# A change to a kernel

A Trainium2 kernel in Tile. Each change is traced through the code before it is run; then its result is given, and at the end why.

## The inputs

From the reference program:

~~~python
D_MODEL = 1024
BATCH = 1
SEQ = 512
DEPTH = 1
D_MIX = 2 * D_MODEL
D_ML = D_MIX // 2
N_ML_HEADS = 4
ML_HEAD_DIM = D_ML // N_ML_HEADS
QK_CONV = 4
ML_CHUNK = 128
D_CV = D_MIX - D_ML
CV_KERNEL = 31
N_IN = 2 * D_ML + D_ML + D_ML + 2 * N_ML_HEADS + 2 * D_CV
D_FF = ((8 * D_MODEL // 3 + 127) // 128) * 128
FFN_KERNEL = 3
N_MOD = 6
EPS = 1e-6
DEPTH_2 = 2
CHUNK = 64
Q_BLOCK = 128
N_MIXERS = 2
FOX_HEADS = 16
FOX_HEAD_DIM = D_MODEL // FOX_HEADS
HGRN_EXPAND = 128
HGRN_HEADS = D_MODEL // HGRN_EXPAND
HGRN_HEAD_DIM = HGRN_EXPAND
D_FF_2 = -(-8 * D_MODEL // (3 * 256)) * 256
N_FOX = (DEPTH_2 + 1) // 2
N_HGRN = DEPTH_2 // 2
_drawn_inputs = setup_inputs
def setup_inputs(seed=0):
    out = dict(first_inputs(seed))
    for name, value in second_inputs(seed + 1).items():
        if name != "x":
            out[name + "_2"] = value
    return out
def setup_inputs(seed=0):
    import zlib
    import numpy as np
    out = dict(_drawn_inputs(seed))
    spreads = {}
    factors = {'qk_conv_b': 8.0,
     'igate_b': 200.0,
     'cv_ln_b': 4.023,
     'ffn_conv_b': 3.252,
     'hgrn_gnorm_2': 133.042}
    for name, (base, spread) in spreads.items():
        noise = np.random.default_rng([zlib.crc32(name.encode()), seed]).standard_normal(out[name].shape)
        drawn = base * np.exp(spread * noise) if base else spread * noise
        out[name] = __import__('jax').numpy.asarray(drawn.astype(out[name].dtype))
    for name, factor in factors.items():
        out[name] = (out[name] * factor).astype(out[name].dtype)
    return out
~~~

## The kernel

This version passes the check below. Parts that the changes do not touch are left out, as marked.

~~~python
from contextlib import contextmanager
import numpy as np
import concourse.bass as bass
import concourse.tile as tile
from concourse import mybir
from concourse.masks import make_identity
F32 = mybir.dt.float32
F32R = mybir.dt.float32r
U8 = mybir.dt.uint8
AF = mybir.ActivationFunctionType
ALU = mybir.AluOpType
PSUM = bass.MemoryType.PSUM
T = 512
HALVES = (slice(0, 256), slice(256, 512))
# ... lines 15 to 20 left out
FOXH = 16
# ... lines 22 to 28 left out
PCOL = {}
# ... lines 30 to 45 left out
        blk = w[:, start + g * 256:start + (g + 1) * 256].reshape(2, 4, 128, 256)
# ... lines 47 to 50 left out
def layout(inp):
    g = {k: np.asarray(v) for k, v in inp.items()}
    out = {}
    out["xT"] = np.ascontiguousarray(g["x"][0].reshape(T, KB, 128).transpose(2, 1, 0)).reshape(128, KB * T)
# ... lines 55 to 84 left out
    def ffn(tag, up, down, first, second):
        out["up" + tag] = units(up, [s for j in range(FFB) for s in (first + 128 * j, second + 128 * j)])
        for i, (c0, n) in enumerate(CHUNKS):
            out["dn%s%d" % (tag, i)] = units(down[c0 * 128:(c0 + n) * 128], seq(0, 8))
    ffn("a", g["ffn_up"][0], g["ffn_down"][0], FFB * 128, 0)
    for i, tag in enumerate("bc"):
        ffn(tag, g["ffn_w_in_2"][i], g["ffn_w_out_2"][i], 0, FFB * 128)
    w = g["fox_w_in_2"][0]
    out["wff"] = np.ascontiguousarray(w[:, 3072:].reshape(KB, 128, FOXH).transpose(1, 0, 2)).reshape(128, 8 * FOXH)
# ... lines 94 to 102 left out
class Weights:
# ... lines 104 to 109 left out
    def load(self, upto):
        k = self.k
        while len(self.raw) < min(upto, len(self.src)):
            n, u = self.src[len(self.raw)]
            ap = k.A[n]
            t = k.wp.tile([128, 1024], F32, name="w", tag="w", bufs=k.bufs["w"])[:, 0:ap.shape[2]]
            k.nc.sync.dma_start(t, ap[u])
            self.raw.append(t)
    def split(self, upto):
        k, nc = self.k, self.k.nc
        while self.done < min(upto, len(self.src)):
# ... lines 121 to 123 left out
            wh = k.wp.tile([128, 1024], F32R, name="wh", tag="wh", bufs=k.bufs["wh"])[:, 0:size]
            nc.scalar.copy(wh, raw)
            wl = k.wp.tile([128, 1024], F32R, name="wl", tag="wl", bufs=k.bufs["wl"])[:, 0:size]
            k.V.tensor_sub(wl, raw, wh.bitcast(F32))
            self.ready.append((wh, wl))
# ... lines 129 to 140 left out
    def take(self, n=128, ahead=2, load=True):
# ... lines 142 to 146 left out
        wh, wl = self.ready.pop(0)
        return v(wh), v(wl)
class Blocks:
    def __init__(self, tiles):
        self.tiles = tiles
    def __getitem__(self, at):
        return self.tiles[at[1] // 4][:, at[1] % 4 * 128:at[1] % 4 * 128 + 128]
class Out:
    def __init__(self, k):
        self.k, self.y, self.last = k, [None] * KB, {}
        self.ss = k.blk("ss")
    def square(self, m, hf):
        k = self.k
        c = slice(0, T) if hf is None else HALVES[hf]
        k.square_acc(self.ss[:, c], self.y[m][:, c], m == 0)
    def r(self, hf):
        return self.k.rms(self.ss[:, HALVES[hf]], D)
class Norm:
    def __init__(self, k, g, gn, name=None):
        self.k, self.g, self.gn, self.name = k, g, gn, name
        self.U, self.rb, self.n, self.done = [], {}, [0, 0], set()
        self.ss, self.last, self.box = None, {}, {"r": {}}
    def chain(self, out, hf):
# ... lines 170 to 174 left out
        self.rb[hf] = k.bcast(r)
# ... lines 176 to 184 left out
    def block(self, j, hf):
        k, nc, c = self.k, self.k.nc, HALVES[hf]
        x, s = k.X[j][:, c], self.gn[:, j:j + 1]
        k.residual(x, self.out.y[j][:, c], self.rb[hf], self.g[:, j:j + 1])
        if len(self.U) <= j:
            self.U.append((k.blk("U", F32R), k.blk("U", F32R)))
        hi, lo = self.U[j][0][:, c], self.U[j][1][:, c]
        nc.scalar.activation(hi, x, AF.Copy, scale=s)
        k.V.scalar_tensor_tensor(lo, x, s, hi.bitcast(F32), op0=ALU.mult, op1=ALU.subtract)
        if self.ss is None:
            self.ss = k.blk("ss")
        k.square_acc(self.ss[:, c], x, j == 0)
    def pre(self, hf):
        k, c = self.k, HALVES[hf]
        yield
        r = self.box["r"][hf] = k.rms(self.ss[:, c], D)
        yield
        if "rb" not in self.box:
            self.box["rb"] = k.blk("rb")
        k.nc.scalar.copy(self.box["rb"][:, c], k.bcast(r))
        self.done.add(hf)
    def get(self, kb, hf):
        k = self.k
        while hf not in self.rb:
# ... lines 209 to 211 left out
    def finish(self):
        while len(self.done) < 2:
            self.k.slot()
        if self.name:
            self.k.dump(self.name, self.k.X)
class ModNorm:
    box = None
    def __init__(self, k, g, gain, shift):
        self.k, self.g, self.gain, self.shift = k, g, gain, shift
        self.U, self.rb, self.n, self.ss = [], {}, [0, 0], None
    def chain(self, out, hf):
# ... lines 223 to 226 left out
        rb = k.bcast(r)
        if self.ss is None:
            self.ss = k.blk("ss")
        for j in range(KB):
            x = k.X[j][:, c]
            k.residual(x, out.y[j][:, c], rb, self.g[:, j:j + 1])
            if j == KB - 1:
                last = k.tmp(shape=[128, 256])
                k.nc.scalar.activation(last, x, AF.Square)
            else:
                k.square_acc(self.ss[:, c], x, j == 0)
            yield
        for _ in range(3):
            yield
        r = k.rms(self.ss[:, c], D, [last])
        yield
        rb = k.tmp(shape=[128, 256])
        k.nc.scalar.copy(rb, k.bcast(r))
        self.rb[hf] = rb
    def get(self, kb, hf):
        k, c = self.k, HALVES[hf]
        while hf not in self.rb:
            k.slot()
        while self.n[hf] < min(kb + 2, KB):
            j = self.n[hf]
            t = k.tmp(shape=[128, 256])
            k.V.tensor_mul(t, k.X[j][:, c], self.rb[hf])
            if len(self.U) <= j:
                self.U.append((k.blk("U", F32R), k.blk("U", F32R)))
            hi, lo = self.U[j][0][:, c], self.U[j][1][:, c]
            for o in (hi, t):
                k.nc.scalar.activation(o, t, AF.Identity, scale=self.gain[:, j:j + 1], bias=self.shift[:, j:j + 1])
            k.V.tensor_sub(lo, t, hi.bitcast(F32))
            self.n[hf] += 1
        return self.U[kb]
    def finish(self):
        self.k.dump("x1", self.k.X)
class Final:
    def __init__(self, k, g):
        self.k, self.g = k, g
    def chain(self, out, hf):
# ... lines 268 to 271 left out
        rb = k.bcast(r)
        o = k.out.rearrange("p (k t) -> p k t", k=KB)
        for j in range(KB):
            x = k.X[j][:, c]
            k.residual(x, out.y[j][:, c], rb, self.g[:, j:j + 1])
# ... lines 277 to 279 left out
class Kernel:
# ... lines 281 to 283 left out
        self.V, self.PE = self.nc.vector, self.nc.tensor
        self.load_ahead = 5
        self.posts, self.sides = [], []
        self.waiting = []
# ... lines 288 to 291 left out
    def blk(self, tag, dt=F32, shape=None):
        return self.bp.tile(shape or [128, T], dt, name=tag, tag=tag, bufs=self.bufs[tag])
    def tmp(self, dt=F32, shape=None):
        return self.blk("t", dt, shape)
    def mm(self, shape=None):
        return self.pp.tile(shape or [128, T], F32, name="mm", tag="mm", bufs=4)
    def ax(self, shape=None):
        return self.pp.tile(shape or [128, T], F32, name="ax", tag="ax", bufs=4)
    def small(self, shape, dt=F32, tag="sm", bufs=6):
        return self.sp.tile(shape, dt, name=tag, tag=tag, bufs=bufs)
    def const(self, shape, name, dt=F32):
        return self.cp.tile(shape, dt, name=name, tag=name)
    def p(self, name, i=0, n=1):
        o, _ = PCOL[name]
# ... lines 306 to 323 left out
    def fill(self, gen, late=1000000):
        p = self.tc.cur_priority
        self.tc.cur_priority = p + late
        for _ in gen:
# ... lines 328 to 339 left out
    def mm3(self, ps, lhs, rhs, start, stop):
        (lh, ll), (rh, rl) = lhs, rhs
        mm = self.PE.matmul
        mm(ps, lh, rh, start=start, stop=False)
        mm(ps, lh, rl, start=False, stop=False)
        mm(ps, ll, rh, start=False, stop=stop)
    def unit(self, U, evac, lag=1):
        wh, wl = self.W.take()
        ps = self.mm()
        kb = wh.shape[1]
        for k in range(kb):
            self.mm3(ps, (wh[:, k], wl[:, k]), U[k], k == 0, k == kb - 1)
# ... lines 352 to 355 left out
    def unit_tok(self, U, evac, lag=1, ax=0):
        ws = [self.W.take(256), self.W.take(256)]
        mm = self.PE.matmul
        for tb in range(4):
            ts = slice(tb * 128, (tb + 1) * 128)
            ps = (self.ax if tb < ax else self.mm)([128, 256])
            for k in range(KB):
                wh, wl = ws[k // 4]
                lh, ll = U[k][0][:, ts], U[k][1][:, ts]
                mm(ps, lh, wh[:, k % 4], start=k == 0, stop=False)
                mm(ps, lh, wl[:, k % 4], start=False, stop=False)
                mm(ps, ll, wh[:, k % 4], start=False, stop=k == 7)
# ... lines 368 to 371 left out
    def group(self, n, get, evacs, kb=KB, ahead=1):
        ws = [self.W.take(ahead=n - 1 + ahead if i == 0 else 0, load=i == 0) for i in range(n)]
        pss = [self.mm() for _ in range(n)]
        for k in range(kb):
            U = get(k)
            for (wh, wl), ps in zip(ws, pss):
                self.mm3(ps, (wh[:, k], wl[:, k]), U, k == 0, k == kb - 1)
            if k == kb - 1:
                for ps, ev in zip(pss, evacs):
                    self.post(lambda ps=ps, ev=ev: ev(ps), 0)
            self.slot()
    def group_halves(self, norm, evacs, extra=None, tag="Q"):
        n = len(evacs)
        ws = [self.W.take(ahead=(5 if n == 4 else 3) if i == 0 else 0, load=i == 0) for i in range(4)]
        ws += [self.W.take_blocks(tag) for _ in range(4, n)]
        pss = [self.mm() if i < 4 else self.ax() for i in range(n)]
        for hf, c in enumerate(HALVES):
# ... lines 389 to 393 left out
            for e, (k, i) in enumerate(sorted(((k, i) for k in range(KB) for i in range(n)), key=key)):
                U = norm.get(k, hf)
# ... lines 396 to 403 left out
        for ps, ev in zip(pss, evacs):
            self.post(lambda ps=ps, ev=ev: ev(ps), 0)
        self.slot()
    def tail(self, F, out, evac, nxt, done=4):
        kb, n = len(F), KB - done
        ws = [self.W.take(ahead=n - 1 if i == 0 else 0, load=i == 0) for i in range(n)]
        pss = [self.mm() for _ in range(n)]
        for hf, c in enumerate(HALVES):
            for i, ((wh, wl), ps) in enumerate(zip(ws, pss)):
                for k in range(kb):
                    self.mm3(ps[:, c], (wh[:, k], wl[:, k]), (F[k][0][:, c], F[k][1][:, c]), k == 0, k == kb - 1)
# ... lines 415 to 419 left out
    def tail_all(self, get, out, evac, nxt):
        ws = [self.W.take(ahead=3 if i == 0 else 0, load=i == 0) for i in range(4)]
        F = []
        for hf, c in enumerate(HALVES):
            pss = {}
            def run(i, k):
                (wh, wl), U = ws[i], F[k]
                self.mm3(pss[i][:, c], (wh[:, k], wl[:, k]), (U[0][:, c], U[1][:, c]), k == 0, k == KB - 1)
# ... lines 428 to 430 left out
            if hf == 0:
                for i in range(4):
                    pss[i] = self.mm()
# ... lines 434 to 441 left out
            for i in todo:
                if hf == 0:
                    ws.append(self.W.take_blocks("H"))
                pss[i] = self.mm()
# ... lines 446 to 452 left out
    def col_sums(self, ps, ss, more=()):
        src, n = [ss, *more], ps.shape[1]
        for i, a in enumerate(src):
# ... lines 456 to 462 left out
    def bcast(self, r):
        n = r.shape[1]
        ps = self.ax([128, n * 128])
        for tb in range(n):
            self.PE.transpose(ps[:, tb * 128:(tb + 1) * 128], r[:, tb:tb + 1].to_broadcast([128, 128]), self.ident)
        return ps
    def rms(self, ss, n, more=()):
        tbs = ss.shape[1] // 128
        ps = self.ax([128, tbs, 128])
        self.col_sums(ps, ss, more)
        v = self.small([128, tbs], tag="v")
        self.V.tensor_scalar(v, ps[:, :, 0], 1.0 / n, EPS, op0=ALU.mult, op1=ALU.add)
        return self.rpow(v)
    def square_acc(self, ss, src, first):
        nc = self.nc
        if first:
            nc.scalar.activation(ss, src, AF.Square)
        else:
            sq = self.tmp(shape=list(src.shape))
            nc.scalar.activation(sq, src, AF.Square)
            self.V.tensor_add(ss, ss, sq)
    def hilo(self, src, tag, tag2=None):
        nc = self.nc
        hi, lo = self.blk(tag, F32R), self.blk(tag2 or tag, F32R)
        nc.scalar.copy(hi, src)
        self.V.tensor_sub(lo, src, hi.bitcast(F32))
        return hi, lo
    def setup(self):
        nc = self.nc
        self.par = self.const([128, NP_], "par")
        nc.sync.dma_start(self.par, self.A["par"])
        self.ident = self.const([128, 128], "ident")
        make_identity(nc, self.ident)
        self.identr = self.const([128, 128], "identr", F32R)
        self.V.tensor_copy(self.identr, self.ident)
        self.ones = self.const([128, 128], "ones")
        self.V.memset(self.ones, 1.0)
        self.sel4 = self.const([128, 1], "sel4")
# ... lines 501 to 503 left out
        self.neghalf = self.const([128, 16], "neghalf")
        self.V.memset(self.neghalf, -0.5)
    def load_x(self):
        X = []
        src = self.A["xT"].rearrange("p (k t) -> p k t", k=KB)
        for k in range(KB):
            t = self.blk("X")
            self.nc.sync.dma_start(t, src[:, k])
            X.append(t)
        return X
    def rows_hilo(self, src, tag):
        n = src.shape[0]
        hi, lo = self.blk(tag, F32R, [n, T]), self.blk(tag, F32R, [n, T])
        self.nc.scalar.copy(hi, src)
        self.V.tensor_sub(lo, src, hi.bitcast(F32))
        return hi, lo
    def row_bcast(self, rows, h):
        hi, lo = rows
        n = hi.shape[0]
        ps = self.ax()
        sel = self.identr[0:n, h:h + 1].to_broadcast([n, 128])
        self.PE.matmul(ps, sel, hi, start=True, stop=False)
        self.PE.matmul(ps, sel, lo, start=False, stop=True)
        return ps
    def ada_load(self, j):
        raw = [self.blk("H") for _ in range(4)]
# ... lines 530 to 532 left out
    def gemv(self, get, n):
        ps = self.ax([128, n])
        for k in range(KB):
            o = k % 4 * 32
            self.PE.matmul(ps[o:o + 32], self.cs[:, k:k + 1].to_broadcast([128, 32]), get(k), start=k < 4, stop=k >= 4)
        s = self.tmp(shape=[128, n])
        self.nc.scalar.copy(s, ps)
        return s
    def to_cols(self, s):
        n = s.shape[1] // 128
        ps = self.ax([128, n, 128])
        for i in range(n):
            self.PE.matmul(ps[:, i], s[:, i * 128:(i + 1) * 128], self.sel4.to_broadcast([128, 128]), start=i == 0, stop=i == n - 1)
# ... lines 546 to 567 left out
    def start(self):
        nc = self.nc
        wg = self.blk("wg", shape=[128, 64])
        nc.sync.dma_start(wg, self.A["wgate"])
        X = self.load_x()
# ... lines 573 to 576 left out
        half_c = self.const([128, 8], "half_c")
        self.V.tensor_scalar(half_c, self.p("c", 0, 8), 0.5, None, op0=ALU.mult)
        th = self.const([128, 8], "thc")
        nc.scalar.activation(th, half_c, AF.Tanh)
        self.cs = self.const([128, 8], "cs")
        self.V.scalar_tensor_tensor(self.cs, th, 1.0, half_c, op0=ALU.add, op1=ALU.mult)
# ... lines 583 to 585 left out
        wgh, wgl = self.blk("wgs", F32R, [128, 8, 8]), self.blk("wgs", F32R, [128, 8, 8])
        wgv = wg.rearrange("p (k n) -> p k n", n=8)
        nc.scalar.copy(wgh, wgv)
        self.V.tensor_sub(wgl, wgv, wgh.bitcast(F32))
        rows, ms, U = {}, {}, []
        def sums(j):
            if j < KB:
                rows[j] = self.gemv(lambda k: raws[j][k // 2][:, k % 2 * 256:k % 2 * 256 + 256], 256)
        def gain(j):
            ps = self.to_cols(rows.pop(j))
# ... lines 596 to 600 left out
        def mod(j):
            m, gp = ms[j]
            t, hi = self.tmp(), self.blk("U", F32R)
            nc.scalar.activation(hi, X[j], AF.Identity, scale=gp, bias=m[:, 0:1])
            nc.scalar.activation(t, X[j], AF.Identity, scale=gp, bias=m[:, 0:1])
            ms[j] = t, hi
        def low(j):
            t, hi = ms.pop(j)
            lo = self.blk("U", F32R)
            self.V.tensor_sub(lo, t, hi.bitcast(F32))
            U.append((hi, lo))
        def norm(j):
            if j < KB:
                self.V.tensor_mul(X[j], X[j], rb)
        ss = [self.blk("ss"), self.blk("ss"), self.tmp()]
        for k in range(KB):
            self.square_acc(ss[(k + 1) // 4], X[k], k in (0, 3, 7))
        r = self.rms(ss[0], D, ss[1:])
        rb = self.tmp()
        sums(0)
        nc.scalar.copy(rb, self.bcast(r))
# ... lines 622 to 630 left out
        gates = self.ax([8, T])
        pss = [self.mm() for _ in range(4)] + [self.ax() for _ in range(2)]
        done = [0] * 6
        for s in range(KB):
# ... lines 635 to 641 left out
            elif 1 < s < 5:
                ws.append(self.W.take_blocks("G" if s == 2 else "Y"))
# ... lines 644 to 647 left out
            def run(part):
                for i, k in part:
                    wh, wl = ws[i]
                    self.mm3(pss[i], (wh[:, k], wl[:, k]), U[k], k == 0, k == KB - 1)
# ... lines 652 to 662 left out
            half = len(todo) // 2
            run(todo[:half])
            nextu(2)
            sums(s + 2)
            run(todo[half:])
            nextu(3)
        return U, gates, pss
    def first(self):
# ... lines 671 to 673 left out
        G, Y = [], []
        cvw = self.p("cv_dw_w", 0, 248)
        th_ = {}
        def ev_gt(j):
            def f(ps):
                th_[j] = self.tmp()
                nc.scalar.activation(th_[j], ps, AF.Tanh, scale=0.5)
            return f
        def conv(j):
            y = self.blk("Y")
            nc.scalar.activation(y, G[j], AF.Identity, scale=cvw[:, 240 + j:241 + j], bias=self.p("cv_dw_b", j))
            yield
            for s in range(1, CVK):
                w = (30 - s) * 8 + j
                self.V.scalar_tensor_tensor(y[:, s:], G[j][:, :T - s], cvw[:, w:w + 1], y[:, s:],
                                            op0=ALU.mult, op1=ALU.add)
                yield
            Y.append(y)
            if j == 1:
                ysum.append(self.blk("ss"))
                self.V.tensor_add(ysum[0], Y[0], Y[1])
# ... lines 695 to 697 left out
        mod = self.const([128, 32], "mod")
        fins = []
        def ev_a(j):
            def f(ps):
                g = self.blk("G")
                self.V.scalar_tensor_tensor(g, th_.pop(j), 1.0, ps, op0=ALU.add, op1=ALU.mult)
                G.append(g)
                self.fill(conv(j))
            return f
        for ps, ev in zip(pss, [ev_gt(0), ev_a(0), ev_gt(1), ev_a(1), ev_gt(2), ev_a(2)]):
# ... lines 708 to 710 left out
        for j in range(3, 8):
            self.unit(U, ev_gt(j))
            self.unit(U, ev_a(j))
            if j in (4, 6):
                fins.append(self.ada_part(mod, j // 2 - 2, "H", "H"))
        V = [[self.blk("X") for _ in range(2)] for _ in range(4)]
        H = [None] * 8
        qk, tho = {}, {}
        def ev_qk(h, i):
            def f(ps):
                blk = (i // 2) * 8 + h * 2 + i % 2
                w = lambda j: self.p("qk_conv_w", j * 16 + blk)
                t = self.tmp()
                nc.scalar.activation(t, ps, AF.Identity, scale=w(3), bias=self.p("qk_conv_b", blk))
                for s in range(1, 4):
                    self.V.scalar_tensor_tensor(t[:, s:], ps[:, :T - s], w(3 - s), t[:, s:], op0=ALU.mult, op1=ALU.add)
                q = self.blk("Q")
# ... lines 728 to 730 left out
        def ev_o(i):
            def f(ps):
                tho[i] = self.blk("Q")
                nc.scalar.activation(tho[i], ps, AF.Tanh, scale=0.5)
            return f
        def ev_v(h):
            def f(tb, ps):
                nc.scalar.copy(V[tb][h // 2][:, (h % 2) * 256:(h % 2) * 256 + 256], ps)
            return f
        for h in range(NH):
# ... lines 741 to 745 left out
            self.side(self.ml_head(h, qk, V, tho, H))
# ... lines 747 to 749 left out
        X = self.X = self.load_x()
        def ev_h(n):
            def f(ps):
                mix.y[n] = self.blk("Q")
                nc.scalar.copy(mix.y[n], ps)
            return f
        def getH(k):
            while H[k] is None:
                self.slot()
            return H[k]
        yhl = []
        self.side(self.y_chain(Y, ysum[0], yhl))
# ... lines 762 to 771 left out
        gm = self.const([128, 8], "gm")
        gp2 = self.const([128, 8], "gp2")
        self.gm2 = self.const([128, 8], "gm2")
        nxt = ModNorm(self, gm, gp2, sh2)
        def ev_y(n, ps, hf):
            c = slice(0, T) if hf is None else HALVES[hf]
# ... lines 778 to 785 left out
        def modulation():
            for _ in range(5):
# ... lines 788 to 790 left out
            for _ in range(9):
# ... lines 792 to 800 left out
        def ada_g2(j):
            if j in (5, 7):
                fins.append(self.ada_part(mod, 4 + j // 2, "G", "Q"))
# ... lines 804 to 812 left out
    def gate_chain(self, ps):
        nc = self.nc
        g8 = self.blk("Q", shape=[8, T])
        self.V.tensor_scalar(g8, ps, self.p("gate_b")[0:8], None, op0=ALU.add)
        F = self.blk("Q", shape=[8, T])
# ... lines 818 to 820 left out
        selI = self.ident[0:8, 0:4]
        selF = self.const([8, 4], "selF")
        self.V.tensor_scalar(selF, self.ident[0:8, 4:8], -1.0, None, op0=ALU.mult)
        yield
        psA = self.ax([4, T])
        self.PE.matmul(psA, selI, g8, start=True, stop=False)
        self.PE.matmul(psA, selF, F, start=False, stop=True)
        psF = self.ax([4, T])
        self.PE.matmul(psF, self.ident[0:8, 4:8], F, start=True, stop=True)
        yield
        Ar = self.blk("Q", shape=[4, T])
        self.V.tensor_copy(Ar, psA)
        M = self.blk("Q", shape=[4, T])
        self.V.tensor_tensor_scan(M, Ar, Ar, 0.0, op0=ALU.max, op1=ALU.max)
        mt = self.blk("Q", shape=[4, T])
        self.V.tensor_add(mt, M, psF)
        negM = self.tmp(shape=[4, T])
        self.V.tensor_scalar(negM, M, -1.0, None, op0=ALU.mult)
        self.negM = self.rows_hilo(negM, "rb")
# ... lines 840 to 842 left out
        for tb in range(4):
            ts = slice(tb * 128, (tb + 1) * 128)
            self.PE.matmul(pc[:, 0, tb], Ar[:, ts], self.ident[0:4, 0:4], start=True, stop=True)
            self.PE.matmul(pc[:, 1, tb], mt[:, ts], self.ident[0:4, 0:4], start=True, stop=True)
        yield
        self.acol = self.const([128, 4, 4], "acol")
        self.V.tensor_copy(self.acol, pc[:, 0])
        self.em2 = self.const([128, 4, 4], "em2")
        nc.scalar.activation(self.em2, pc[:, 1], AF.Exp, scale=-2.0)
        self.dump("gates", [Ar, mt])
    def ml_head(self, h, qk, V, tho, H):
# ... lines 854 to 861 left out
        for sb in range(4):
            n = T - sb * 128
            e = self.tmp()
            nc.scalar.activation(e[:, :n], nb[:, sb * 128:], AF.Exp, bias=self.acol[:, sb, h:h + 1])
            nc.gpsimd.affine_select(out=e[:, 0:128], in_=e[:, 0:128], pattern=[[1, 128]],
                                    compare_op=ALU.is_ge, fill=0.0, base=0, channel_multiplier=-1)
            E.append(e)
        def scores(sb):
            n = T - sb * 128
# ... lines 871 to 875 left out
        def mul(sb, s):
            n = T - sb * 128
# ... lines 878 to 888 left out
        ds = self.tmp()
# ... lines 890 to 895 left out
        ssq = self.tmp()
        for e in range(2):
            ps = self.ax()
            c0 = (h % 2) * 256 + e * 128
            for sb in range(4):
                self.PE.matmul(ps[:, sb * 128:], V[sb][h // 2][:, c0:c0 + 128], E[sb][:, :T - sb * 128],
                               start=sb == 0, stop=sb == 3)
            num.append(ps)
            if e:
                yield
                sq = self.tmp()
# ... lines 907 to 918 left out
        self.V.tensor_scalar(d2, d2, EPS, None, op0=ALU.mult)
# ... lines 920 to 924 left out
        rb = self.bcast(r)
        yield
        rbs = self.tmp()
        nc.scalar.copy(rbs, rb)
        hn = []
        for e in range(2):
            t = self.tmp()
# ... lines 932 to 935 left out
        for e in range(2):
# ... lines 937 to 940 left out
            H[hb] = self.hilo(t, "H")
    def y_chain(self, Y, ys, out):
        nc = self.nc
        for _ in range(3):
# ... lines 945 to 947 left out
        vs = self.blk("ss")
        for j in range(8):
            yield
            self.V.scalar_tensor_tensor(Y[j], mu, -1.0 / D, Y[j], op0=ALU.mult, op1=ALU.add)
            if j < 7:
                self.square_acc(vs, Y[j], j == 0)
            else:
                sq = self.tmp()
                nc.scalar.activation(sq, Y[j], AF.Square)
# ... lines 957 to 959 left out
        rb = self.blk("rb")
        nc.scalar.copy(rb, self.bcast(r))
        for j in range(8):
            yield
            t = self.tmp()
            self.V.scalar_tensor_tensor(t, Y[j], self.p("cv_ln_g", j), rb, op0=ALU.mult, op1=ALU.mult)
            nc.scalar.activation(t, t, AF.Silu, bias=self.p("cv_ln_b", j))
            self.dump("y%d" % j, [t])
            out.append(self.hilo(t, "G", "Y"))
    def cum_logsig(self, out, x, n):
        nc = self.nc
        a = self.tmp(shape=[n, T])
# ... lines 972 to 976 left out
        b = self.tmp(shape=[n, T])
        self.V.scalar_tensor_tensor(b, x, 0.0, a, op0=ALU.min, op1=ALU.subtract)
        for tb in range(4):
            ts = slice(tb * 128, (tb + 1) * 128)
# ... lines 981 to 983 left out
    def residual(self, x, y, rb, g):
        t = self.tmp(shape=list(x.shape))
        self.V.tensor_mul(t, y, rb)
        self.V.scalar_tensor_tensor(x, t, g, x, op0=ALU.mult, op1=ALU.add)
    def ffn(self, norm, nxt, beside=lambda j: None):
# ... lines 989 to 993 left out
        def ev_g(j):
            def f(ps):
                s_[j] = s = self.tmp()
                if box is None:
                    t = self.ffn_conv(ps, FFB + j)
                else:
                    t = self.tmp()
                    self.V.tensor_mul(t, ps, box["rb"])
                nc.scalar.activation(s, t, AF.Silu)
                if box is not None:
                    self.V.tensor_mul(s, s, box["rb"])
            return f
        def ev_u(j, F):
            def f(ps):
# ... lines 1008 to 1010 left out
                F.append(self.hilo(s, "H"))
            return f
        def ev_d(ci, m, ps, hf=None):
            c = slice(0, T) if hf is None else HALVES[hf]
            if ci == 0:
                acc[m] = self.blk("Y")
                nc.scalar.copy(acc[m], ps)
# ... lines 1018 to 1021 left out
        for ci, (c0, n) in enumerate(CHUNKS):
            F = []
            js = list(range(c0, c0 + n))
            if ci == 0:
                m = 3
                self.group_halves(norm, [e for j in range(m) for e in (ev_g(j), ev_u(j, F))], tag="H" if box is None else "G")
# ... lines 1028 to 1035 left out
                return F[k]
            ev = lambda m: lambda ps, ci=ci: ev_d(ci, m, ps)
            self.group(2, getF, [ev(0), ev(1)], kb=n)
            last = ci == len(CHUNKS) - 1
            for m in range(2, 4 if last else 8):
                self.unit(F, ev(m))
            if last:
                self.tail(F, out, lambda m, ps, hf: ev_d(ci, m, ps, hf), nxt)
    def ffn_conv(self, ps, b):
        nc = self.nc
        t = self.tmp()
        w = lambda i: self.p("ffn_conv_w", i * 44 + b)
        nc.scalar.activation(t, ps, AF.Identity, scale=w(2), bias=self.p("ffn_conv_b", b))
        for s in (1, 2):
            self.V.scalar_tensor_tensor(t[:, s:], ps[:, :T - s], w(2 - s), t[:, s:], op0=ALU.mult, op1=ALU.add)
        return t
    def gains(self, layer, i):
        return self.p("norm_gains", (layer * 4 + i) * 8, 8)
    def proj_out(self, O, nxt):
        out = Out(self)
        def ev(m, ps, hf=None):
            c = slice(0, T) if hf is None else HALVES[hf]
            if out.y[m] is None:
                out.y[m] = self.blk("Y")
            self.nc.scalar.copy(out.y[m][:, c], ps[:, c])
            out.square(m, hf)
        def get(k):
            while O[k] is None:
                self.slot()
            return O[k]
        self.rate = 1.5
        self.group(3, get, [lambda ps, m=m: ev(m, ps) for m in range(3)])
        self.unit(O, lambda ps: ev(3, ps))
        self.drain()
        self.rate = 1.0
        self.tail(O, out, ev, nxt)
    def fox(self, norm, nxt):
        nc = self.nc
        U, box = norm.U, norm.box
        wfh, wfl = self.wf
        V = [[self.blk("G") for _ in range(2)] for _ in range(4)]
        qs, ks, O = {}, {}, [None] * 8
        fl = self.ax([FOXH, T])
        def extra(k, u, c):
            self.mm3(fl[:, c], (wfh[:, k], wfl[:, k]), u, k == 0, k == 7)
        half = lambda b: slice(b * 64, (b + 1) * 64)
        def ev_q(p):
# ... lines 1083 to 1102 stand in the diff
            def f(tb, ps):
                nc.scalar.activation(V[tb][g // 2][:, (g % 2) * 256:(g % 2) * 256 + 256], ps, AF.Copy,
                                     scale=box["r"][tb // 2][:, tb % 2:tb % 2 + 1])
            return f
        gate = self.fox_gate(fl, box)
        def first(ps):
            for _ in range(3):
                next(gate)
            ev_q(0)(ps)
        self.group_halves(norm, [first, ev_k(0), ev_q(1), ev_k(1)], extra=extra)
        self.maxside, self.rate = 2, 1.0
        self.side(gate)
        for p in range(8):
            if p % 2 == 0:
                self.unit_tok(U, ev_v(p // 2), ax=2 if p == 0 else 0)
            if p >= 2:
                self.unit(U, ev_q(p))
                self.unit(U, ev_k(p))
            self.side(self.fox_pair(p, qs, ks, V, O))
        self.proj_out(O, nxt)
    def fox_gate(self, ps, box):
        nc = self.nc
# ... lines 1125 to 1140 stand in the diff
        mm = self.PE.matmul
        while p not in ks or getattr(self, "C", None) is None:
# ... lines 1143 to 1150 stand in the diff
        sums = self.small([128, 2, 4], tag="sums")
        def logits(*tbs):
            L = [self.ax() for _ in range(2)]
            o, out = 0, []
            for tb in tbs:
                n = tb * 128
                out.append([L[b][:, o:o + n + 128] for b in range(2)])
                o += n + 128
            for tb, o in zip(tbs, out):
                for b in range(2):
# ... lines 1161 to 1176 stand in the diff
        L3 = logits(3)
        yield
        soft(3, L3[0])
        L2 = logits(2)
        yield
        soft(2, L2[0])
        L1 = logits(1, 0)
        yield
        soft(1, L1[0])
        soft(0, L1[1])
        rs = self.small([128, 2, 4], tag="rs")
        self.V.reciprocal(rs, sums)
        for tb in (3, 2, 0, 1):
            for b in range(2):
                self.V.tensor_scalar(pr[b][tb], pr[b][tb], rs[:, b, tb:tb + 1], None, op0=ALU.mult)
        yield
        yield
        def trans(bank, b, *tbs):
            o = 0
            for tb in tbs:
                for sb in range(tb + 1):
                    self.PE.transpose(bank[:, o:o + 128], pr[b][tb][:, sb * 128:(sb + 1) * 128], self.ident)
                    o += 128
            return bank
        T3 = [trans(self.ax(), b, 3) for b in range(2)]
        yield
        nc.scalar.copy(e3[0], T3[0])
        self.V.tensor_copy(e3[1], T3[1])
        T2 = [trans(self.ax(), b, 2, 0) for b in range(2)]
        yield
        nc.scalar.copy(e2[0], T2[0])
        self.V.tensor_copy(e2[1], T2[1])
        T1 = self.ax([128, 2, 256])
        for b in range(2):
            trans(T1[:, b], b, 1)
        yield
        nc.scalar.copy(e1, T1)
        yield
        po = self.ax()
        blocks = [(tb, sb) for tb in (3, 2, 0, 1) for sb in range(tb + 1)]
        for tb, sb in blocks:
            for b in range(2):
                h = 2 * p + b
                mm(po[b * 64:(b + 1) * 64, tb * 128:(tb + 1) * 128],
                   V[sb][h // 8][:, (h % 8) * 64:(h % 8 + 1) * 64], pr[b][tb][:, sb * 128:(sb + 1) * 128],
                   start=(tb, sb) == blocks[0], stop=(tb, sb) == blocks[-1])
        yield
        if self.dump_fn:
            t = self.tmp()
            nc.scalar.copy(t, po)
            self.dump("foxo%d" % p, [t])
        O[p] = self.hilo(po, "H")
    def lower_bound(self):
        nc = self.nc
        t = self.p("lb", 0, 24)
        row = lambda a, i: a[:, i * 8:(i + 1) * 8]
        mx = self.const([128, 8], "lbm")
        self.V.tensor_max(mx, row(t, 0), row(t, 1))
        self.V.tensor_max(mx, mx, row(t, 2))
        e = self.const([128, 24], "lbe")
        for i in range(3):
            self.V.tensor_sub(row(e, i), row(t, i), mx)
        nc.scalar.activation(e, e, AF.Exp)
        a = self.const([128, 8], "lba")
        self.V.tensor_add(a, row(e, 0), row(e, 1))
        s = self.const([128, 8], "lbs")
        self.V.tensor_add(s, a, row(e, 2))
        self.V.reciprocal(s, s)
        self.lb = self.const([128, 8], "lbv")
        self.V.tensor_mul(self.lb, a, s)
        self.oml = self.const([128, 8], "oml")
        self.V.tensor_scalar(self.oml, self.lb, -1.0, 1.0, op0=ALU.mult, op1=ALU.add)
    def level_masks(self):
        nc = self.nc
        m = self.const([128, 7, 64], "lmask", U8)
        for i, B in enumerate((64, 32, 16, 8, 4, 2, 1)):
            f = self.tmp(shape=[128, 64])
            nc.gpsimd.memset(f, 1.0)
            nn = 64 // B
            if nn > 1:
                v, pat = f.rearrange("p (n b) -> p n b", b=B), lambda s: [[s, nn], [0, B]]
            else:
                v, pat = f, lambda s: [[0, B]]
            nc.gpsimd.affine_select(out=v, in_=v, pattern=pat(-2 * B), compare_op=ALU.is_ge, fill=0.0,
                                    base=0, channel_multiplier=1)
            nc.gpsimd.affine_select(out=v, in_=v, pattern=pat(2 * B), compare_op=ALU.is_ge, fill=0.0,
                                    base=B - 1, channel_multiplier=-1)
            self.V.tensor_copy(m[:, i], f)
        self.lmask = m
    def fox_setup(self):
        nc = self.nc
        n = 8 * FOXH
        wf = self.blk("G", shape=[128, n])
        nc.sync.dma_start(wf, self.A["wff"])
        wfh, wfl = self.const([128, 8, FOXH], "wfh", F32R), self.const([128, 8, FOXH], "wfl", F32R)
        wfv = wf.rearrange("p (k n) -> p k n", n=FOXH)
# ... lines 1273 to 1288 stand in the diff
        Fs, qs, gs, O = {}, {}, {}, [None] * 8
        V = [[None] * 2 for _ in range(4)]
        def ev_f(h):
            def f(ps):
                t = self.tmp()
                self.V.tensor_mul(t, ps, box["rb"])
                nc.scalar.activation(t, t, AF.Sigmoid)
                f = self.blk("G")
                self.V.tensor_scalar(f, t, self.oml[:, h:h + 1], self.lb[:, h:h + 1], op0=ALU.mult, op1=ALU.add)
                Fs[h] = f
            return f
        def ev_q(h):
            def f(ps):
                q = self.blk("Q")
                self.V.tensor_mul(q, ps, box["rb"])
                qs[h] = q
            return f
        def ev_g(h):
            def f(ps):
                g = self.blk("Q")
                self.V.tensor_mul(g, ps, box["rb"])
                nc.scalar.activation(g, g, AF.Silu)
                gs[h] = g
            return f
        def ev_v(g):
            def f(tb, ps):
                if V[tb][g // 2] is None:
                    V[tb][g // 2] = self.blk("Y")
                nc.scalar.activation(V[tb][g // 2][:, (g % 2) * 256:(g % 2) * 256 + 256], ps, AF.Copy,
                                     scale=box["r"][tb // 2][:, tb % 2:tb % 2 + 1])
            return f
        self.group_halves(norm, [ev_f(h) for h in range(6)])
        for h in range(6, 8):
            self.unit(U, ev_f(h))
        self.maxside, self.rate = 3, 1.1
        for h in range(6):
            self.side(self.hgrn_head(h, Fs, qs, gs, V, O))
            self.unit(U, ev_q(h))
            self.unit(U, ev_g(h))
            if h % 2 == 0:
                self.unit_tok(U, ev_v(h // 2))
        for h in (6, 7):
            self.side(self.hgrn_head(h, Fs, qs, gs, V, O))
            self.unit(U, ev_q(h))
        self.unit_tok(U, ev_v(3))
        for h in (6, 7):
            self.unit(U, ev_g(h))
        self.proj_out(O, nxt)
    def hgrn_head(self, h, Fs, qs, gs, V, O):
# ... lines 1338 to 1340 left out
        kk, bl = Fs[h], self.blk("Q")
# ... lines 1342 to 1344 left out
        for tb in range(4):
            ts = slice(tb * 128, (tb + 1) * 128)
            self.V.tensor_tensor_scan(bl[:, ts], self.ones, bl[:, ts], 0.0, op0=ALU.mult, op1=ALU.add)
        while h not in qs:
            yield
        q = qs[h]
        mm = self.PE.matmul
        pd = self.ax()
        for i in range(4):
            ts = slice(i * 128, (i + 1) * 128)
            mm(pd[:, ts], kk[:, ts], q[:, ts], start=True, stop=True)
        Pd = self.tmp()
        i4 = lambda a: a.rearrange("p (i n) -> p i n", n=128)
        def factors(B):
            v = lambda a: a.rearrange("p (n two b) -> p n two b", two=2, b=B)
            nn = T // (2 * B)
            bm = v(bl)[:, :, 0, B - 1:B].to_broadcast([128, nn, B])
            W = self.tmp()
# ... lines 1363 to 1370 left out
        def prod(W):
            ps = self.ax()
            for i in range(4):
                ts = slice(i * 128, (i + 1) * 128)
                mm(ps[:, ts], W[:, ts], W[:, ts], start=True, stop=True)
            return ps
        def put(li, B, ps):
            half = lambda a: a.rearrange("p (i n two b) -> p i n two b", i=4, two=2, b=B)[:, :, :, 1]
            self.V.copy_predicated(half(Pd), self.lmask[:, li].rearrange("p (n b) -> p n b", b=B)[:, None]
                                           .to_broadcast([128, 4, 64 // B, B]), half(ps))
        Bs = (64, 32, 16, 8, 4, 2, 1)
        W = factors(Bs[0])
        yield
        self.V.tensor_tensor(i4(Pd), i4(pd), self.ident[:, None, :].to_broadcast([128, 4, 128]), op=ALU.mult)
        ps = None
        for li, B in enumerate(Bs):
# ... lines 1387 to 1392 left out
            W = Wn
# ... lines 1394 to 1396 left out
        EL, ER = self.tmp(), self.tmp()
# ... lines 1398 to 1401 left out
        nc.scalar.activation(et[:, 0:1], tot(1), AF.Exp)
        nc.scalar.activation(et[:, 1:2], tot(2), AF.Exp)
        put(6, 1, ps)
        yield
        self.V.tensor_mul(EL[:, 0:384], EL[:, 0:384], kk[:, 0:384])
        self.V.tensor_mul(ER[:, 0:384], ER[:, 0:384], q[:, 128:])
        self.V.tensor_scalar(tile_(EL, 3), tile_(EL, 0), et[:, 0:1], None, op0=ALU.mult)
        self.V.tensor_scalar(tile_(ER, 3), tile_(ER, 2), et[:, 1:2], None, op0=ALU.mult)
        yield
        po1 = self.ax([128, 2, 128])
        mm(po1[:, 0], tile_(EL, 0), tile_(ER, 0), start=True, stop=True)
        mm(po1[:, 1], tile_(EL, 2), tile_(ER, 2), start=True, stop=True)
        po2 = self.ax([128, 2, 256])
        for i, l in enumerate((3, 1)):
            for j, r in enumerate((1, 3)):
                mm(po2[:, i, j * 128:(j + 1) * 128], tile_(EL, l), tile_(ER, r), start=True, stop=True)
        yield
        P1 = EL[:, 0:256].rearrange("p (i n) -> p i n", i=2)
        nc.scalar.copy(P1, po1)
        P2 = ER.rearrange("p (i n) -> p i n", i=2)
        nc.scalar.copy(P2, po2)
        yield
        while V[3][h // 4] is None or h not in gs:
            yield
        po = self.ax()
        vs = lambda s: V[s][h // 4][:, (h % 4) * 128:(h % 4 + 1) * 128]
        for i in range(4):
            mm(tile_(po, i), vs(i), tile_(Pd, i), start=i == 0, stop=False)
        mm(tile_(po, 1), vs(0), P1[:, 0], start=False, stop=False)
        mm(tile_(po, 3), vs(2), P1[:, 1], start=False, stop=False)
        mm(po[:, 256:], vs(0), P2[:, 0], start=False, stop=False)
        mm(po[:, 256:], vs(1), P2[:, 1], start=False, stop=True)
        yield
        sq = self.tmp()
        nc.scalar.activation(sq, po, AF.Square)
        yield
        r = self.rms(sq, 128)
        yield
        rbo = self.bcast(r)
        yield
        rbs = self.tmp()
        nc.scalar.copy(rbs, rbo)
        o = self.tmp()
        self.V.scalar_tensor_tensor(o, po, self.p("gnorm"), rbs, op0=ALU.mult, op1=ALU.mult)
        self.V.tensor_mul(o, o, gs[h])
        self.dump("hgo%d" % h, [o])
# ... lines 1448 to 1454 stand in the diff
        for h in range(NH):
            names += some("wqk", 4 * h, 4 * h + 4) + some("wv", 2 * h, 2 * h + 2) + some("wo", 2 * h, 2 * h + 2)
        names += every("woh") + every("woy")
        def ffn(tag):
            out = []
            for i, (c0, n) in enumerate(CHUNKS):
                out += some("up" + tag, 2 * c0, 2 * (c0 + n)) + every("dn%s%d" % (tag, i))
            return out
        names += ffn("a") + some("wfqk", 0, 4)
        for p in range(8):
            if p % 2 == 0:
                names += some("wfv", p, p + 2)
            if p >= 2:
                names += some("wfqk", 2 * p, 2 * p + 2)
        names += every("wfo") + ffn("b") + every("whf")
        for h in range(6):
            names += some("whqg", 2 * h, 2 * h + 2)
            if h % 2 == 0:
                names += some("whv", h, h + 2)
        names += some("whqg", 12, 13) + some("whqg", 14, 15) + some("whv", 6, 8) + some("whqg", 13, 14) + some("whqg", 15, 16)
        names += every("who") + ffn("c")
        with tc.tile_pool(name="cp", bufs=1) as self.cp, tc.tile_pool(name="sp", bufs=8) as self.sp, \
                tc.tile_pool(name="bp", bufs=1) as self.bp, tc.tile_pool(name="wp", bufs=1) as self.wp, \
                tc.tile_pool(name="pp", bufs=1, space=PSUM) as self.pp, tc.manual_schedule(engines={mybir.EngineType.PE, mybir.EngineType.SP}):
            self.W = Weights(self, names)
            self.setup()
            norm, beside = self.first()
            nxt = Norm(self, self.gm2, self.gains(0, 0), "x2")
            self.ffn(norm, nxt, beside)
            if self.stop == 1:
                return
            norm, nxt = nxt, Norm(self, self.gains(0, 1), self.gains(0, 2), "xmid0")
            self.fox(norm, nxt)
            if self.stop == 2:
                return
            norm, nxt = nxt, Norm(self, self.gains(0, 3), self.gains(1, 0), "xend0")
            self.ffn(norm, nxt)
            if self.stop == 3:
                return
            norm, nxt = nxt, Norm(self, self.gains(1, 1), self.gains(1, 2), "xmid1")
            self.hgrn(norm, nxt)
            if self.stop == 4:
                return
            norm, nxt = nxt, Final(self, self.gains(1, 3))
            self.ffn(norm, nxt)
            self.drain()
def kernel(**inputs):
# ... lines 1502 to 1508 stand in the diff
        Kernel(tc, A, out).run()
    r = run_bass_kernel_spmd(nc, [{"in_" + n: a for n, a in arrays.items()}], core_ids=[0])
    y = np.asarray(r.results[0]["out_0_dram"]).reshape(128, KB, T)
    return np.ascontiguousarray(y.transpose(2, 1, 0)).reshape(1, T, D)
~~~

## The check

Each version is built for the chip and then run in the instruction-level simulator with its race detector on. The run must end, and the outputs must be finite and agree with the reference within bounds. A version can fail by a data race, a semaphore race, a deadlock, NaN or inf, wrong values, a read of memory that it has not written, or a refusal by the build. The simulator fills memory that was never written with NaN and refuses most reads of bytes that still belong to an earlier tile. Tile gives a tile its slot at its first write; tiles of one tag take their slots in the order in which the code first writes them, while other ready work may be reordered; a deadlock over slots is found when the kernel is built.

## Change 1, to the kernel above

~~~diff
--- before.py
+++ after.py
@@ -1083,20 +1083,23 @@
             def f(ps):
                 v = self.blk("Q")
                 self.V.scalar_tensor_tensor(v, ps, -0.125, box["rb"], op0=ALU.mult, op1=ALU.mult)
-                qs[p] = [self.blk("Y", F32R) for _ in range(2)]
-                for b, q in enumerate(qs[p]):
+                qs[p] = [self.blk("Y", F32R) for _ in range(2)], [self.blk("Z", F32R) for _ in range(2)]
+                for b, (q, q2) in enumerate(zip(*qs[p])):
+                    nc.gpsimd.memset(q2[half(1 - b)].bitcast(F32), 1.0)
                     nc.scalar.copy(q[half(b)], v[half(b)])
                     self.V.tensor_sub(q[half(1 - b)], v[half(b)], q[half(b)].bitcast(F32))
+                    nc.scalar.copy(q2[half(b)], q[half(b)].bitcast(F32))
             return f
         def ev_k(p):
             def f(ps):
                 v = self.blk("Q")
                 self.V.tensor_mul(v, ps, box["rb"])
-                hi, lo = [self.blk("Y", F32R) for _ in range(2)], self.blk("Q", F32R)
-                for b, k in enumerate(hi):
+                hi, lo = [self.blk("Y", F32R) for _ in range(2)], [self.blk("Z", F32R) for _ in range(2)]
+                for b, (k, k2) in enumerate(zip(hi, lo)):
+                    nc.gpsimd.memset(k2[half(1 - b)].bitcast(F32), 0.0)
                     nc.scalar.copy(k[half(b)], v[half(b)])
                     nc.scalar.copy(k[half(1 - b)], v[half(b)])
-                    self.V.tensor_sub(lo[half(b)], v[half(b)], k[half(b)].bitcast(F32))
+                    self.V.tensor_sub(k2[half(b)], v[half(b)], k[half(b)].bitcast(F32))
                 ks[p] = hi, lo
             return f
         def ev_v(g):
@@ -1125,16 +1128,13 @@
         fl = self.tmp(shape=[FOXH, T])
         self.V.tensor_mul(fl, ps, box["rb"][0:FOXH])
         self.V.tensor_scalar(fl, fl, self.p("fox_b")[0:FOXH], None, op0=ALU.add)
-        Z = self.tmp(shape=[64, T])
-        self.V.memset(Z, 0.0)
-        C = Z[0:FOXH]
+        C = self.tmp(shape=[FOXH, T])
         yield
         yield from self.cum_logsig(C, fl, FOXH)
         yield
-        rows = self.blk("Q", F32R)
-        for o in (0, 64):
-            nc.scalar.copy(rows[o:o + 64], Z)
-            self.V.tensor_sub(rows[o + 32:o + 32 + FOXH], C, rows[0:FOXH].bitcast(F32))
+        rows = self.blk("rb", F32R, [64, T])
+        nc.scalar.copy(rows[0:FOXH], C)
+        self.V.tensor_sub(rows[32:32 + FOXH], C, rows[0:FOXH].bitcast(F32))
         self.C = rows
     def fox_pair(self, p, qs, ks, V, O):
         nc = self.nc
@@ -1143,8 +1143,12 @@
             yield
         for _ in range(4 if p == 0 else 2):
             yield
-        q, (k, kl) = qs[p], ks[p]
-        sel = [self.selc[b * 64:b * 64 + 64, 2 * p + b:2 * p + b + 1].to_broadcast([64, 128]) for b in range(2)]
+        (q, q2), (k, k2) = qs[p], ks[p]
+        for b in range(2):
+            for o in (0, 32):
+                h = 2 * p + b
+                r = (1 - b) * 64 + o
+                nc.sync.dma_start(k2[b][r:r + 1].bitcast(F32), self.C[o + h:o + h + 1].bitcast(F32))
         e1 = self.blk("Q", shape=[128, 2, 256])
         e3, e2 = [self.tmp(), self.tmp()], [self.tmp(), self.tmp()]
         pr = [[e2[b][:, 384:], e1[:, b], e2[b][:, 0:384], e3[b]] for b in range(2)]
@@ -1161,16 +1165,13 @@
                     mm(o[b], q[b][:, tb * 128:tb * 128 + 128], k[b][:, :tb * 128 + 128], start=tb == tbs[0], stop=False)
             for tb, o in zip(tbs, out):
                 for b in range(2):
-                    hs = slice(b * 64, (b + 1) * 64)
-                    mm(o[b], q[b][hs, tb * 128:tb * 128 + 128], kl[hs, :tb * 128 + 128], start=False, stop=False)
-                    mm(o[b], sel[b], self.C[hs, :tb * 128 + 128], start=False, stop=False)
-            for tb, o in zip(tbs, out):
-                for b in range(2):
-                    mm(o[b][:, tb * 128:], self.identr, self.maskr, start=False, stop=tb == tbs[-1])
+                    mm(o[b], q2[b][:, tb * 128:tb * 128 + 128], k2[b][:, :tb * 128 + 128], start=False, stop=tb == tbs[-1])
             return out
         def soft(tb, L):
             for b in range(2):
                 e = pr[b][tb]
+                diag = L[b][:, tb * 128:]
+                self.V.tensor_add(diag, diag, self.maskb)
                 mn = self.small([128, 1], tag="mn")
                 self.V.tensor_reduce(out=mn, in_=L[b], axis=mybir.AxisListType.X, op=ALU.min)
                 nc.scalar.activation(e, L[b], AF.Exp, scale=-1.0, bias=mn, accum_out=sums[:, b, tb:tb + 1])
@@ -1273,16 +1274,10 @@
         nc.scalar.copy(wfh, wfv)
         self.V.tensor_sub(wfl, wfv, wfh.bitcast(F32))
         self.wf = wfh, wfl
-        maskb = self.tmp(shape=[128, 128])
-        nc.gpsimd.memset(maskb, 0.0)
-        nc.gpsimd.affine_select(out=maskb, in_=maskb, pattern=[[-1, 128]], compare_op=ALU.is_ge,
+        self.maskb = self.const([128, 128], "maskb")
+        nc.gpsimd.memset(self.maskb, 0.0)
+        nc.gpsimd.affine_select(out=self.maskb, in_=self.maskb, pattern=[[-1, 128]], compare_op=ALU.is_ge,
                                 fill=1.0e30, base=0, channel_multiplier=1)
-        self.selc = self.const([128, FOXH], "selc", F32R)
-        for o in (0, 64):
-            rows = self.ident[o:o + 64]
-            self.V.tensor_add(self.selc[o:o + 64], rows[:, o:o + FOXH], rows[:, o + 32:o + 32 + FOXH])
-        self.maskr = self.const([128, 128], "maskr", F32R)
-        nc.scalar.copy(self.maskr, maskb)
     def hgrn(self, norm, nxt):
         nc = self.nc
         U, box = norm.U, norm.box
@@ -1448,7 +1443,7 @@
         O[h] = self.hilo(o, "H")
     def run(self):
         tc, nc = self.tc, self.nc
-        self.bufs = {"w": 3, "wh": 4, "wl": 4, "X": 8, "U": 16, "Y": 8, "G": 8, "Q": 8, "H": 16, "t": 8, "rb": 2, "ss": 3, "wg": 1, "wgs": 2}
+        self.bufs = {"w": 3, "wh": 4, "wl": 4, "X": 8, "U": 16, "Y": 8, "G": 8, "Q": 8, "Z": 7, "H": 16, "t": 8, "rb": 2, "ss": 3, "wg": 1, "wgs": 2}
         every = lambda n: [(n, range(self.A[n].shape[0]))]
         some = lambda n, a, b: [(n, range(a, b))]
         names = every("wglu")
@@ -1502,7 +1497,7 @@
     import concourse.bacc as bacc
     from concourse.bass_utils import run_bass_kernel_spmd
     arrays = layout(inputs)
-    nc = bacc.Bacc("TRN2", target_bir_lowering=False, num_devices=1)
+    nc = bacc.Bacc("TRN2", target_bir_lowering=False, num_devices=1, dynamic_dma_scratch_size=1024)
     A = {n: nc.dram_tensor("in_" + n, a.shape, F32, kind="ExternalInput").ap() for n, a in arrays.items()}
     out = nc.dram_tensor("out_0_dram", (128, KB * T), F32, kind="ExternalOutput").ap()
     with tile.TileContext(nc) as tc:
~~~

### Trace

1. Hunks in order.
- ev_q: adds two `"Z"` tiles per pair (q2), a gpsimd memset to 1.0 on `half(1 - b)`, and a ScalarE copy of q hi into `half(b)`.
- ev_k: `lo` changes from one Q tile to two `"Z"` tiles (k2), with a gpsimd memset to 0.0 on one half and k lo on the other.
- fox_gate: C becomes a [16, T] tmp; `rows` moves from Q to `"rb"`, [64, T], holding hi in rows 0:16 and lo in 32:48.
- fox_pair: `sel` is removed; four one-row SP DMAs copy C hi and C lo into k2.
- logits and soft: the kl, sel and mask matmuls become one q2·k2 matmul; the mask becomes a VectorE add in PSUM.
- fox_setup: `maskb` becomes a constant; `selc` and `maskr` go.
- bufs gains `"Z": 7`; the Bacc call gains `dynamic_dma_scratch_size=1024`.

2. Do the sums stay the same? q[b] has hi in half b and lo in the other half, and k[b] has k hi in both, so the first matmul is unchanged. For q2·k2, half b gives qhi·klo. The other half multiplies 1.0 by zeros, except at rows `(1 - b) * 64 + 0` and `+ 32`, which carry C[h] hi and lo. For p=0, b=0 those are rows 64 and 96; for p=7, b=1 they are rows 0 and 32 with h=15, read from C rows 15 and 47. The logits match the former sum of kl and sel·C.

3. Is every byte of q2 and k2 written? Memset covers half 1-b; the copy or subtract covers half b. Rows 16:32 and 48:64 of `rows` are unwritten, but the DMAs read only o+h with h at most 15, hence 0..15 and 32..47. No unwritten read follows.

4. The mask. `diag = L[b][:, tb * 128:]` is the last 128 columns of an [128, n+128] slice, where the identity matmul used to add maskr. The add has one PSUM input (diag), one SBUF input and an fp32 output, which the Trainium skill allows for VectorE: at most one PSUM tensor input, 4-byte writes. It precedes the min and the exp. `stop=tb == tbs[-1]` falls on the last group, and `start` is only on the first tb in the bank. For logits(1, 0), tb=1 opens the bank; tb=0 finds cleared bits and overwrites. Values hold.

5. Operand legality. gpsimd memsets target SBUF. Both sides of the new DMAs are bitcast to F32, so no cast happens on the SP queue, where the Trainium skill says a cast is not available. The q2 ones and the C rows reach an F32R tile through an F32 view. 1.0 and 0.0 are exact, and the C rows were written as F32R. The Trainium skill does not say whether a builder objects to such a producer, so this stays a residual risk.

6. Space. Seven Z tiles at 2048 bytes are 14336 bytes per partition. If the DMA scratch falls from 16384 to 1024, 15360 bytes are freed. `selc` returns 64 bytes; maskr and maskb are both 512. Growth is under what is freed, though pool totals cannot be formed from the printed lines.

7. The `"rb"` tag, 2 slots. In fox, box["rb"] holds one and rows the other. The next rb comes from `pre` of the following Norm, after proj_out has waited for every O. By then ev_k(7) and every DMA from C precede it in code. Two slots suffice.

8. The `"Z"` tag, 7 slots. `group_halves(norm, [first, ev_k(0), ev_q(1), ev_k(1)])` posts four evacuations at once. First writes in order: z0,z1 = q2 of pair 0; z2,z3 = k2 of pair 0; z4,z5 = q2 of pair 1; z6,z7 = k2 of pair 1. That is eight tiles. z7 (k2[1] of pair 1) needs one of z0..z6 back. z4..z6 belong to pair 1, and all are read in its own last logits. So z7 must wait for pair 0's `L1 = logits(1, 0)`, its last read of z0..z3.

9. Can pair 0 reach logits(1, 0) before anything needing z7 blocks PE or SP? Both engines are under `manual_schedule`, so they keep code order. Code order follows the side generators. After `unit_tok` of p=0 come `self.side(self.fox_pair(0...))` and, with nothing emitted between, `self.side(self.fox_pair(1...))`, because `p >= 2` and `p % 2 == 0` both fail for p=1. `self.maxside` is 2. ks[0] and ks[1] are both set by group_halves.

10. Steps by hand, if sides take turns: pair 0 does `for _ in range(4 if p == 0 else 2)`, thus four yields; its DMAs and L3 come on step 5, L2 on step 6, L1 on step 7. Pair 1 yields twice; its DMAs and L3 come on step 3. If the gate ended during unit_tok, both start together and pair 1 leads by two steps. If the gate is still running and pair 1 takes its place when it ends, pair 1 starts about one step late and still leads by one. Pair 0 would need a lead of four or more.

11. Consequence under that order. SP meets pair 1's DMA into k2[1] = z7 first. It waits for the memset of z7, which waits for a slot. The slot needs pair 0's logits. Those need pair 0's DMAs, queued behind on SP, and also stand behind pair 1's L3 on PE, which itself reads z7. The cycle closes on both engines. The former code had no such tie: kl was a Q tile and no SP transfer stood inside the pair.

12. Is it closed elsewhere? `side`, `slot` and `drain` lie in omitted lines, so the turn order is not shown. A scheduler that runs the older side to its seventh step before starting the newer one would avoid the cycle. Reordering of gpsimd work does not help, because z7 has no free slot.

13. Later pairs: ev_q(2) and ev_k(2) need z8..z11, which are released by pairs 0 and 1. These wait on earlier code if pair 1 has got through, so the first trip is the tightest.

14. Weighing: arithmetic, coverage and PSUM use hold. The eight-into-seven count is certain from the printed lines; the cycle then depends on pair 1 not trailing pair 0 by four steps, and the 4-versus-2 yields point the other way. The forecast is a slot deadlock found at the build, with the hidden side scheduling as the main doubt and the F32 views of F32R tiles as a lesser one.

Verdict before the run: it deadlocks (chance of passing: 35 in 100).

### Result

The version deadlocked.

~~~text
DeadlockException: Deadlock detected!
Tile Z_7711 (needed by I-7716, InstMemset from kernel.py::1099) is waiting for a slot of tag 'Z' (without tag= or offset=, a tile's tag is its name) of pool 'bp' (bufs=7); all of that tag's slots are held by Z_7668, Z_7669, Z_7682, Z_7683, Z_7696, Z_7697, Z_7710.
Tile wh_8124 (needed by I-8125, InstTensorCopy from kernel.py::125) is waiting for a slot of tag 'wh' (without tag= or offset=, a tile's tag is its name) of pool 'wp' (bufs=4); all of that tag's slots are held by wh_7722, wh_7732, wh_7850, wh_7856.
If the tiles on a line above must be live at the same time, raise bufs= for their tag or give some of them another tag.
  line 1503, in kernel: with tile.TileContext(nc) as tc:
~~~

## Trying a fix

Steps 8 to 11 found it: `Z_7711`, awaited by `InstMemset`, is the eighth tile; `Z_7668` to `Z_7710` hold the seven slots. The waiting `wh_8124` is likely downstream. A repair needs eight places; idle `"ss"` supplies them without more SBUF.

~~~diff
--- before.py
+++ after.py
@@ -1095,5 +1095,5 @@
                 v = self.blk("Q")
                 self.V.tensor_mul(v, ps, box["rb"])
-                hi, lo = [self.blk("Y", F32R) for _ in range(2)], [self.blk("Z", F32R) for _ in range(2)]
+                hi, lo = [self.blk("Y", F32R) for _ in range(2)], [self.blk("Z", F32R), self.blk("ss", F32R)]
                 for b, (k, k2) in enumerate(zip(hi, lo)):
                     nc.gpsimd.memset(k2[half(1 - b)].bitcast(F32), 0.0)
~~~

Two pairs now need six of seven Z slots and two of three `"ss"` slots, with no added space. The incoming norm's sums are likely consumed before `ev_k`, and `Out.ss` is first written after every pair. Later pairs reuse slots at the same logits as the eight Y tiles. An SBUF overflow, or an objection to F32 views of F32R tiles, could still be hidden; both seem less likely than a pass. Chance of passing: 77 in 100.

The patched version passed the check.

The pass bears out that the deadlock goes once the eight tiles of both pairs have places, with the row copies still on SP; the patched version was not run on a chip. Eight places are one repair and not the only possible one: a turn order as in step 12, with pair 0 through its last logits first, would free a slot for the eighth tile. The patch cures the fault and gives up no part of the change. That `"ss"` is "idle" rested on left-out lines, where earlier sums are read; the run shows only that its slots suffice. `"Z": 7` now holds one slot more than two pairs need.

## Why change 1 failed

The deciding rule comes from the message and the code: tiles of one tag that must be live together need as many slots as there are tiles. A pair's q2 and k2 are released only after its `logits(1, 0)`, so both pairs' four tiles must have places if pair 1 is ordered first. In the earlier kernel kl was a Q tile, no DMA stood in the pair, and two pairs' eight `"Y"` tiles had eight slots.

On a chip. The build stops while the instructions are being ordered, so no program exists and nothing reaches a chip.

The trace in hindsight. Step 8 decided it, and its count holds. Steps 9 to 11 estimate the turn order from the yields, and step 12 rightly leaves it open: `side`, `slot` and `drain` are left out, and the message does not show whether SP or PE closed the cycle first. The patched version keeps the F32 views of F32R tiles, the mask add in PSUM, the `"rb"` rows and the SP copies, so step 5's doubt about the builder is settled for this check. No second fault showed.

To carry over. When a change puts new tiles under a tag, count the first writes before the first possible release against `bufs`. Where they are more, check whether an engine in fixed code order waits on a tile beyond `bufs` ahead of the work that frees an earlier one.
